# A change to a kernel

A Trainium2 kernel in raw Bass. Each change is traced through the code before it is run; then its result is given, and at the end why.

## The inputs

From the reference program:

~~~python
D_MODEL = 1024
BATCH = 1
SEQ = 512
DEPTH = 1
HEAD_DIM = 64
ATTN_PAIRS = ((128, 1), (512, 4), (2048, 16))
ATTN_GROUPS = 3
ATTN_HEADS_PER_GROUP = 8
ATTN_BLOCK = 64
ROPE_THETA = 10000.0
RET_HEADS = 8
RET_QK_DIM = 64
RET_V_DIM = 128
RET_CHUNK = 128
MOE_GROUPS = 8
MOE_EXPERTS_PER_GROUP = 8
MOE_N_EXPERTS = MOE_GROUPS * MOE_EXPERTS_PER_GROUP
MOE_TOP_K = 2
MOE_HIDDEN = 512
MOE_BLOCK = 128
NORM_EPS = 1e-6
ATTN_W = ATTN_GROUPS * ATTN_HEADS_PER_GROUP * HEAD_DIM
ATTN_OUT_W = ATTN_HEADS_PER_GROUP * HEAD_DIM
RET_QK_W = RET_HEADS * RET_QK_DIM
RET_V_W = RET_HEADS * RET_V_DIM
IN_SPLIT_POINTS = (ATTN_W, 2 * ATTN_W, 3 * ATTN_W,
                   3 * ATTN_W + RET_QK_W, 3 * ATTN_W + 2 * RET_QK_W,
                   3 * ATTN_W + 2 * RET_QK_W + RET_V_W,
                   3 * ATTN_W + 2 * RET_QK_W + 2 * RET_V_W)
IN_W = IN_SPLIT_POINTS[-1] + 2 * D_MODEL
DEPTH_2 = 2
D_MIX = D_MODEL
MLA_HEADS = 4
MLA_NOPE = 128
MLA_ROPE = 64
MLA_V = 128
def setup_inputs(seed=0):
    out = dict(first_inputs(seed))
    for name, value in second_inputs(seed + 1).items():
        if name != "x":
            out[name + "_2"] = value
    return out
def setup_inputs(seed=0):
    import zlib
    import numpy as np
    out = dict(_drawn_inputs(seed))
    spreads = {}
    factors = {'b_branch_gate': 5.31,
     'ret_gn_w': 2.783,
     'moe_b_group': 6.992,
     'moe_b_expert': 3.96,
     'norm_final_w': 2.682,
     'g_qn_2': 8.0,
     'g_kvn_2': 8.0,
     's_pool_2': 8.0,
     'b_mconv_2': 8.0,
     'b_i_2': 64.0,
     'g_mh_2': 8.0,
     'b_fconv_2': 8.0}
    for name, (base, spread) in spreads.items():
        noise = np.random.default_rng([zlib.crc32(name.encode()), seed]).standard_normal(out[name].shape)
        drawn = base * np.exp(spread * noise) if base else spread * noise
        out[name] = __import__('jax').numpy.asarray(drawn.astype(out[name].dtype))
    for name, factor in factors.items():
        out[name] = (out[name] * factor).astype(out[name].dtype)
    return out
~~~

## The kernel

This version passes the check below. Parts that the changes do not touch are left out, as marked.

~~~python
import numpy as np
import concourse.bass as bass
from concourse import mybir
from contextlib import ExitStack
f32 = mybir.dt.float32
i32 = mybir.dt.int32
ALU = mybir.AluOpType
ACT = mybir.ActivationFunctionType
AX = mybir.AxisListType
P = 128
S = 512
T = S // P
D = 1024
KT = D // P
EPS = 1e-6
# ... lines 16 to 69 left out
STEPS = ([("A", q, g, t) for q in range(4) for g in range(AG) for t in range(T)]
# ... lines 71 to 103 left out
def tile(t, n=P):
    return slice(t * n, (t + 1) * n)
# ... lines 106 to 120 left out
def persistent(arena):
    m = Mem()
    m.arena = arena
    sp = Space(arena)
    m.h = sp(T, D)
    m.aT = sp(KT, S)
# ... lines 127 to 129 left out
def mixer_memory(arena):
    m = persistent(arena)
    sp = Space(arena, m.free)
# ... lines 133 to 138 left out
    m.gnw, m.gate_b, m.half = sp(D), sp(16), sp(1)
# ... lines 140 to 193 left out
def sp_first(sp, A, m, G):
    w_in = A["w_in"][0].rearrange("(k p) n -> p k n", p=P)
    for c in range(NSLOT):
        for src, n, dst in MLOADS[c]:
            sp.dma_start(m.ring[c][:, :, dst:dst + n], w_in[:, :, src:src + n])\
              .then_inc(G[f"w_in{c}"], 16)
def sp_mixer(sp, A, m, G):
    need = Need(sp)
    w_in = A["w_in"][0].rearrange("(k p) n -> p k n", p=P)
    for c, parts in enumerate(MLOADS):
# ... lines 204 to 207 left out
        for src, n, dst in parts:
            sp.dma_start(m.ring[c % NSLOT][:, :, dst:dst + n], w_in[:, :, src:src + n])\
# ... lines 210 to 218 left out
def pe_mixer(nc, pe, m, G, banks):
    need = Need(pe)
    for s in range(NSTEP):
        if s < NPROJ:
            kind, a, b, t = STEPS[s]
# ... lines 224 to 227 left out
            for k in range(KT):
                if kind == "G":
                    ins = pe.matmul(banks[s % 2][:, :], w[:, k, tile(b)], m.aT[:, k, :],
                                    start=(k == 0), stop=(k == KT - 1))
                else:
                    ins = pe.matmul(banks[s % 2][:, 0:CW], m.aT[:, k, tile(t)], w[:, k, :],
# ... lines 234 to 266 left out
        if u and u[0] == "att":
# ... lines 268 to 271 left out
            def turn(i):
# ... lines 273 to 277 left out
            turn(0)
            for i in range(len(chunks)):
                if i + 1 < len(chunks):
                    turn(i + 1)
# ... lines 282 to 303 left out
def act_mixer(nc, act, A, m, G, banks):
    need = Need(act)
    step = Tick(act, G["act_step"])
    for s in range(NSTEP):
        if s < NPROJ:
            kind, a, b, t = STEPS[s]
            bank = banks[s % 2]
            need(G["proj_done"], s + 1)
            if kind in ("A", "R1"):
                need(G["rope_read"], ropes_to(s))
            if kind == "A":
                need(G["pv_done"], 8 * (a - 1))
                act.activation(m.v[a % 2][:, t, b, :], bank[:, 2 * HP2:3 * HP2], ACT.Copy)\
                   .then_inc(G["proj_read"], 1)
            if kind == "R1":
                need(G["ro_done"], 2 * (a - 1))
                act.activation(m.rv[a % 2][:, t, tile(0)], bank[:, 2 * P:3 * P], ACT.Copy)\
                   .then_inc(G["proj_read"], 1)
            if kind == "R2":
                need(G["ry_ready"], 2 * (a - 1))
                act.activation(m.rv[a % 2][:, t, tile(1)], bank[:, 0:P], ACT.Copy)
                act.activation(m.rg[a % 2][:, t, :], bank[:, P:3 * P], ACT.Silu)\
                   .then_inc(G["proj_read"], 1)
            if kind == "G":
                j = 2 * a + b
                need(G["smalls_in"], 32)
                act.activation(m.gates[:, j, :], bank[:, :], ACT.Sigmoid, bias=m.gate_b[:, j:j + 1])\
                   .then_inc(G["proj_read"], 1)
        if s - 1 in ROPES:
            n = ROPES.index(s - 1)
            kind, a, b, t = STEPS[s - 1]
            need(G["t_done"], n + 1)
            src = banks[2][:, 0:2 * P].rearrange("p (i c) -> p i c", i=2)
            if kind == "A":
                need(G["s_done"], 8 * (a - 1))
                dst = m.qk[a % 2][:, b, :, tile(t)]
            else:
                need(G["rs_done"], 8 * (a - 1))
                dst = m.rqk[a % 2][:, :, tile(t)]
            act.activation(dst, src, ACT.Copy).then_inc(G["qk_ready"], 1)
        u = UNITS.get(s - 1)
        if u and u[0] == "att":
# ... lines 346 to 348 left out
            for i, ch in enumerate(att_chunks(u[3])):
                need(G["pt_done"], n0 + i + 1)
                act.activation(m.pt[:, 4 * i * P:(4 * i + len(ch)) * P],
                               banks[6 + (n0 + i) % 2][:, 0:P * len(ch)], ACT.Copy)\
                   .then_inc(G["pt_ready"], 1)
        u = UNITS.get(s)
        if u and u[0] == "att":
# ... lines 356 to 358 left out
            act.activation(m.ssb[a % 2][:, 0:n], m.ssb[a % 2][:, 0:n], ACT.Exp, scale=HD ** -0.5,
                           bias=m.negm[a % 2], accum_out=m.den[a % 2]).then_inc(G["exp_done"], 1)
        u = UNITS.get(s + 1)
        if u and u[0] == "ret":
# ... lines 363 to 365 left out
            for i in range(2):
                act.activation(m.e12[:, i, :], m.tabs[:, i, :], ACT.Exp, scale=m.lg[:, i, r:r + 1])\
                   .then_inc(G["e_ready"], 1)
def dve_mixer(nc, dve, m, G, banks):
# ... lines 370 to 389 left out
    for sn in range(NSTEP):
# ... lines 391 to 404 left out
        if u and u[0] == "att":
# ... lines 406 to 410 left out
            for g in range(AG):
# ... lines 412 to 414 left out
                k = step(dve.tensor_tensor_reduce(
                    out=m.ssb[a % 2][:, at:at + n], in0=banks[3 + g][:, 0:n],
                    in1=m.masks[:, g, c0:c0 + n], scale=1.0, scalar=-3.0e38, op0=ALU.add,
# ... lines 418 to 420 left out
                    in1=m.masks[:, g, c0:c0 + n], scale=1.0, scalar=-3.0e38, op0=ALU.add,
# ... lines 422 to 450 left out
        if u and u[0] == "ret":
# ... lines 452 to 461 left out
                    step(ins)
            ins.then_inc(G["var_ready"], 1)
            step.wait(step.n)
            dve.wait_ge(G["var_ready"], r + 1)
            need(G["rstd_ready"], r + 1)
            need(G["ry_ready"], r)
            for t in range(T):
                ins = dve.tensor_scalar(m.rn[:, t, :], banks[7][:, tile(t)], m.bmv[:, t, 0:1],
                                        m.rstd[:, t:t + 1], ALU.subtract, ALU.mult)
                if t < T - 1:
                    step(ins)
            ins.then_inc(G["rn_ready"], 1)
def pool_mixer(nc, pool, A, m, G):
    need = Need(pool)
    step = Tick(pool, G["pool_step"])
    pool.memset(m.half, -0.5).then_inc(G["pool_step"], 1)
    step.n += 1
    for s in range(NSTEP):
        if s < NPROJ and s in ROPES:
            n = ROPES.index(s)
            need(G["rope_read"], n + 1)
            need(G["t_done"], n - 1)
            pool.tensor_tensor(m.rot[n % 2], m.ra[n % 2].rearrange("p a b c -> p (a b c)"),
                               m.rb[n % 2].rearrange("p a b c -> p (a b c)"), ALU.add)\
                .then_inc(G["rot_ready"], 1)
        u = UNITS.get(s + 1)
        if u and u[0] == "ret":
            r = RET_UNITS.index(u)
            need(G["e_ready"], 2 * (r + 1))
            need(G["sd_ready"], 4 * (r - 1))
            step.wait(step(pool.tensor_tensor(m.dt[r % 2], m.e12[:, 0, :], m.e12[:, 1, :], ALU.mult)))
            pool.tensor_tensor(m.dt[r % 2], m.dt[r % 2], m.tabs[:, 2, :], ALU.add)\
                .then_inc(G["dt_ready"], 1)
        u = UNITS.get(s - 1)
        if u and u[0] == "ret":
            r, (_, hp, k, _) = RET_UNITS.index(u), u
            need(G["var_ready"], r + 1)
            step.wait(step(pool.tensor_scalar(m.rstd, m.bmv[:, :, 1], EPS, None, ALU.add)))
            pool.tensor_tensor(m.rstd, m.rstd, m.half.broadcast_to([P, T]), ALU.pow)\
                .then_inc(G["rstd_ready"], 1)
            need(G["rn_ready"], r + 1)
            need(G["proj_read"], 48 + 8 * (hp + 1))
            need(G["smalls_in"], 32)
            step.wait(step(pool.tensor_tensor(m.rn2, m.rn, m.rg[hp % 2][:, :, tile(k)], ALU.mult)))
            w = m.gnw[:, tile(r)].unsqueeze(1).broadcast_to([P, T, RV])
            pool.tensor_tensor(m.y_ret[:, :, tile(r)], m.rn2, w, ALU.mult).then_inc(G["ry_ready"], 1)
def mixer_block(nc, m, G, banks, A):
    with nc.Block() as block:
        @block.sync
        def _(sp):
            consts = A["consts"]
            cols, _ = const_columns()
            def table(dst, name, sem):
                a, n = cols[name]
                sp.dma_start(dst, consts[:, a:a + n]).then_inc(G[sem], 16)
            for i, name in enumerate(("ret_decay_fwd", "ret_decay_bwd")):
                sp.dma_start(m.decay[:, i, :], A[name][0].partition_broadcast(P)).then_inc(G["tables_in"], 16)
            sp.dma_start(m.trig, consts[:, cols["cos"][0]:cols["cos"][0] + 3 * T * HD // 2])\
              .then_inc(G["tables_in"], 16)
            sp.dma_start(m.tabs.rearrange("p a b -> p (a b)"),
                         consts[:, cols["fwd"][0]:cols["fwd"][0] + 3 * WB]).then_inc(G["tables_in"], 16)
            sp_first(sp, A, m, G)
            sp.dma_start(m.masks.rearrange("p a b -> p (a b)"),
                         consts[:, cols["mask0"][0]:cols["mask0"][0] + 3 * WB]).then_inc(G["mask_in"], 16)
            sp.dma_start(m.gnw, A["ret_gn_w"][0].partition_broadcast(P)).then_inc(G["smalls_in"], 16)
            sp.dma_start(m.gate_b, A["b_branch_gate"][0].rearrange("(a p) -> p a", p=P),
                         allow_slow_non_contiguous=True).then_inc(G["smalls_in"], 16)
            sp_mixer(sp, A, m, G)
        @block.tensor
        def _(pe):
            pe_mixer(nc, pe, m, G, banks)
        @block.scalar
        def _(act):
            act.wait_ge(G["lg_half"], 1)
            act.activation(m.ls[:, 1, :], m.ls[:, 0, :], ACT.Exp).then_inc(G["lg_half"], 1)
            act_mixer(nc, act, A, m, G, banks)
        @block.vector
        def _(dve):
            dve_mixer(nc, dve, m, G, banks)
        @block.gpsimd
# ... lines 542 to 561 stand in the diff
            sp.dma_start(m.nw, w.partition_broadcast(P)).then_inc(G["norm_w_in"], 16)
            if b is not None:
                sp.dma_start(m.nb, b.partition_broadcast(P)).then_inc(G["norm_w_in"], 16)
        @block.scalar
        def _(act):
            for t in range(T):
# ... lines 568 to 606 stand in the diff
                        dve.bn_stats(m.nst[:, t, 6 * i:6 * i + 6], m.h[:, t, 512 * i:512 * i + 512])\
# ... lines 608 to 637 stand in the diff
                ins.then_inc(G["turned"], 1)
MERGE_SEMS = ["y_turned", "yT_ready", "branch_done", "gated", "mT_ready", "mix_done", "mix_added",
              "x_again"] + [f"merge_in{i}" for i in range(NSLOT)]
def merge_memory(m):
    at = m.rqk_at
    m.yT = Space(m.arena, at)(12, S)
    m.g1 = [Space(m.arena, m.dt_at + 2 * S * i)(2, S) for i in range(2)]
    m.mring = [Space(m.arena, m.ring_at + KT * CW * i)(12, 256) for i in range(NSLOT)]
    m.mT = m.aT
def merge_block(nc, m, G, banks, A):
    merge_memory(m)
    with nc.Block() as block:
        @block.sync
        def _(sp):
            wa = A["w_attn_branch"][0].rearrange("(k p) n -> p k n", p=P)
            wr = A["w_ret_branch"][0].rearrange("(k p) n -> p k n", p=P)
            wo = A["w_out"][0].rearrange("(k p) n -> p k n", p=P)
            for c in range(8):
                if 3 <= c < 7:
                    sp.wait_ge(G["branch_done"], 4 * (c - 3 + 1))
                if c == 7:
                    sp.wait_ge(G["mix_done"], T)
                cs = slice(256 * (c % 4), 256 * (c % 4) + 256)
                if c < 4:
                    sp.dma_start(m.mring[c % 3][:, 0:4, :], wa[:, :, cs]).then_inc(G[f"merge_in{c % 3}"], 16)
                    sp.dma_start(m.mring[c % 3][:, 4:12, :], wr[:, :, cs]).then_inc(G[f"merge_in{c % 3}"], 16)
                else:
                    sp.dma_start(m.mring[c % 3][:, 0:8, :], wo[:, :, cs]).then_inc(G[f"merge_in{c % 3}"], 16)
            sp.dma_start(m.h, A["x"][0].rearrange("(t p) n -> p t n", p=P)).then_inc(G["x_again"], 16)
        def slot_in(c):
            return 16 * sum(2 if i < 4 else 1 for i in range(c % 3, c + 1, 3))
        @block.tensor
        def _(pe):
            for i in range(3 * T):
                t, k = i // 3, i % 3
                if i >= 4:
                    pe.wait_ge(G["yT_ready"], i - 3)
                src = m.y_att[:, t, :] if k == 0 else m.y_ret[:, t, 512 * (k - 1):512 * k]
                for j in range(4):
                    ins = pe.transpose(banks[i % 4][:, tile(j)], src[:, tile(j)], m.ident)
                ins.then_inc(G["y_turned"], 1)
            for j in range(KT):
                c = j // 2
                pe.wait_ge(G[f"merge_in{c % 3}"], slot_in(c))
                pe.wait_ge(G["yT_ready"], 3 * T)
                for i, (k0, k1) in enumerate(((0, 4), (4, 12))):
                    if j >= 2:
                        pe.wait_ge(G["gated"], 2 * (j - 2) + i + 1)
                    for k in range(k0, k1):
                        ins = pe.matmul(banks[2 * (j % 2) + i][:, :], m.mring[c % 3][:, k, tile(j % 2)],
                                        m.yT[:, k, :], start=(k == k0), stop=(k == k1 - 1))
                    ins.then_inc(G["branch_done"], 1)
            for n in range(4 * T):
                c, t = n // T, n % T
                pe.wait_ge(G[f"merge_in{(4 + c) % 3}"], slot_in(4 + c))
                pe.wait_ge(G["mT_ready"], KT)
                if n >= 4:
                    pe.wait_ge(G["mix_added"], n - 3)
                for k in range(KT):
                    ins = pe.matmul(banks[4 + n % 4][:, 0:256], m.mT[:, k, tile(t)],
                                    m.mring[(4 + c) % 3][:, k, :], start=(k == 0), stop=(k == KT - 1))
                ins.then_inc(G["mix_done"], 1)
        @block.scalar
        def _(act):
            for i in range(3 * T):
                t, k = i // 3, i % 3
                act.wait_ge(G["y_turned"], i + 1)
                act.activation(m.yT[:, 4 * k:4 * k + 4, tile(t)],
                               banks[i % 4][:, :].rearrange("p (a c) -> p a c", a=4), ACT.Copy)\
                   .then_inc(G["yT_ready"], 1)
        @block.vector
        def _(dve):
            for j in range(KT):
                for i in range(2):
                    dve.wait_ge(G["branch_done"], 2 * j + i + 1)
                    if j >= 2:
                        dve.wait_ge(G["mT_ready"], j - 1)
                    dve.tensor_tensor(m.g1[j % 2][:, i, :], banks[2 * (j % 2) + i][:, :],
                                      m.gates[:, KT * i + j, :], ALU.mult).then_inc(G["gated"], 1)
            dve.wait_ge(G["x_again"], 16)
# ... lines 718 to 732 left out
FF = 512
# ... lines 734 to 740 left out
def moe_memory(arena):
    m = persistent(arena)
    sp = Space(arena, m.free)
    m.hn = sp(T, D)
# ... lines 745 to 748 left out
    m.before, m.ones = sp(P), sp(P)
# ... lines 750 to 765 left out
    m.G = sp(T, P)
# ... lines 767 to 776 left out
def router_block(nc, m, G, banks, A, eb_dram, y_slots):
    cols, _ = const_columns()
    consts = A["consts"]
    with nc.Block() as block:
        @block.sync
        def _(sp):
            def load(dst, src, slow=False):
                sp.dma_start(dst, src, allow_slow_non_contiguous=True).then_inc(G["rw_in"], 16)
# ... lines 785 to 788 left out
            for dst, name in ((m.iota, "iota"), (m.before, "before"), (m.ones, "ones"), (m.piota, "piota")):
                load(dst, consts[:, cols[name][0]:cols[name][0] + cols[name][1]])
# ... lines 791 to 796 left out
        def _(pe):
            pe.wait_ge(G["rw_in"], 128)
            for t in range(T):
                for k in range(KT):
                    ins = pe.matmul(banks[t][:, 0:NG + NE], m.aT[:, k, tile(t)], m.rw[:, k, :],
# ... lines 802 to 827 left out
        def _(dve):
# ... lines 829 to 850 left out
            step(dve.tensor_tensor(m.r8[0], gl, over(gmax, 8), ALU.subtract))
# ... lines 852 to 862 left out
            do(dve.tensor_tensor(m.r1[2], m2, m1, ALU.subtract))
# ... lines 864 to 888 left out
            do(dve.tensor_tensor(m.e64[3], m.e64[2], m.e64[1], ALU.subtract))
# ... lines 890 to 900 left out
            do(dve.scalar_tensor_tensor(ost, ost, float(MAIN - 1), eid, ALU.add, ALU.subtract))
# ... lines 902 to 915 left out
def moe_block(nc, m, G, banks, A, y_slots):
    w1, w3, w2 = A["moe_w1"][0], A["moe_w3"][0], A["moe_w2"][0]
    NIT = NE // 4
    turned = banks[2][:, :].rearrange("p (f c) -> p f c", f=FF // P)
# ... lines 920 to 928 left out
    with nc.Block() as block:
# ... lines 930 to 1028 left out
        def _(act):
# ... lines 1030 to 1032 left out
            def xt_copy(n):
                for d in range(2):
                    act.wait_ge(G["gather_done"], n + d + 1)
                    act.activation(m.xt[:, 4 * d:4 * d + 4, :],
                                   banks[5 + d][:, :].rearrange("p (a c) -> p a c", a=4), ACT.Copy)\
                       .then_inc(G["xt_ready"], 1)
            xt_copy(0)
            with act.Fori(0, NIT) as i:
                for pr in range(2):
# ... lines 1042 to 1044 left out
                    act.activation(m.ht, turned[:, :, 0:2 * CAP], ACT.Copy)\
# ... lines 1046 to 1053 left out
            with act.If(n > 0):
                with act.Fori(0, n) as j:
                    act.wait_ge(G["ov_gathered"], j + 1)
                    act.activation(m.xt[:, :, 0:CAP],
                                   banks[5][:, 0:KT * CAP].rearrange("p (a c) -> p a c", a=KT), ACT.Copy)\
# ... lines 1059 to 1062 left out
                    act.activation(m.ht[:, :, 0:CAP],
                                   turned[:, :, 0:CAP], ACT.Copy)\
# ... lines 1065 to 1134 left out
L2 = 2
# ... lines 1136 to 1138 left out
XH, XD = 4, 64
DFF = 2816
NJ = DFF // P
ALPHA = (2 * L2) ** 0.25
LN_EPS = 1e-5
# ... lines 1144 to 1147 left out
def layer_memory(arena):
    m = persistent(arena)
    sp = Space(arena, m.free)
# ... lines 1151 to 1156 left out
    sp.at = m.norm_at + 8300
# ... lines 1158 to 1207 left out
    m.mixT = m.aT
# ... lines 1209 to 1229 left out
        self.G, self.eng, self.layer, self.seen = G, eng, layer, {}
# ... lines 1231 to 1280 left out
def layer_mixer_block(nc, m, G, banks, A, l, own_counts):
# ... lines 1282 to 1288 left out
    with nc.Block() as block:
        @block.sync
        def _(sp):
            need = At(G, sp, l)
            w = A["w_in_2"][l].rearrange("(k p) n -> p k n", p=P)
            def load(name, dst, src):
                sp.dma_start(dst, src, allow_slow_non_contiguous=True).then_inc(G[name], 16)
# ... lines 1296 to 1304 left out
            for dst, name in ((m.wp, "w_pool_2"), (m.wmq, "w_mq_2"), (m.wmk, "w_mk_2")):
                load("l_small", dst, A[name][l].rearrange("(a b) c d -> (b c) a d", b=2))
# ... lines 1307 to 1319 left out
        def _(pe):
# ... lines 1321 to 1331 left out
            for t in range(T):
                group(t, [(m.aT[:, k, tile(t)], s0[:, k, 0:QL]) for k in ks],
                      banks[t % 2][:, 0:QL], [("lw_in0", 16)])
            for t in range(T):
                group(4 + t, [(m.aT[:, k, tile(t)], s1[:, k, 0:328]) for k in ks],
                      banks[t % 2][:, 0:328], [("lw_in1", 32)])
            for t in range(T):
                group(8 + t, [(m.aT[:, k, tile(t)], s2[:, k, 0:256]) for k in ks],
                      banks[t % 2][:, 0:256], [("lw_in2", 16)])
            for j in range(2):
                group(12 + j, [(s2[:, k, 256 + P * j:256 + P * j + P], m.aT[:, k, :]) for k in ks],
                      banks[j][:, :])
            for t in range(T):
                group(14 + t, [(m.aT[:, k, tile(t)], s0[:, k, :]) for k in ks],
# ... lines 1346 to 1479 left out
        def _(act):
            need = At(G, act, l)
            for n in range(18):
                bank = banks[n % 2]
                need("l_proj", n + 1)
                if n < 8:
                    t, i = n % 4, n // 4
                    c0, width, lat = ((0, QL, QL), (QL, 328, KL))[i]
                    act.activation(m.raw[:, t, c0:c0 + width], bank[:, 0:width], ACT.Copy)
                    need("l_read", n - 1)
                    act.activation(m.wt[n % 2][:, 0:lat], bank[:, 0:lat], ACT.Square,
                                   accum_out=m.ssq[:, i, t:t + 1]).then_inc(G["l_read"], 1)
                elif n < 12:
                    act.activation(m.xp[:, n - 8, :], bank[:, 0:256], ACT.Copy).then_inc(G["l_read"], 1)
                elif n < 14:
                    act.activation(m.xq[:, n - 12, 3:], bank[:, :], ACT.Copy).then_inc(G["l_read"], 1)
                else:
                    t = n - 14
                    act.activation(m.vx[:, t, :, 0:XD], bank[:, 0:256].rearrange("p (h d) -> p h d", h=XH),
                                   ACT.Copy)
# ... lines 1500 to 1502 left out
            for pr in range(2):
                need("l_pool", pr + 1)
                act.activation(m.yp[:, pr, :], banks[6 + pr][:, :], ACT.Copy).then_inc(G["l_poolr"], 1)
            need("l_small", LAYER_COUNTS["l_small"])
            for pr in range(2):
                need("l_pw", pr + 1)
                act.activation(m.mixT[:, 4 + pr, :], banks[6 + pr][:, :], ACT.Copy,
                               scale=m.spool[:, pr:pr + 1]).then_inc(G["l_pmix"], 1)
            for n in range(22, 26):
                need("l_proj", n + 1)
                act.activation(m.vt[:, n - 22, :], banks[n % 2][:, :], ACT.Copy).then_inc(G["l_read"], 1)
            for t in range(T):
                need("l_qturn", t + 1)
                act.activation(m.qpT[:, :, tile(t)],
                               banks[4 + t % 2][:, 0:256].rearrange("p (a c) -> p a c", a=2), ACT.Copy)\
                   .then_inc(G["l_qT"], 1)
            for n in range(26, 34):
                need("l_proj", n + 1)
                dst = m.knT[:, n - 26, :] if n < 30 else m.qnT[:, n - 30, :]
                act.activation(dst, banks[n % 2][:, :], ACT.Copy).then_inc(G["l_read"], 1)
# ... lines 1523 to 1525 left out
            for y in range(4):
                need("l_mqk", y + 1)
                act.activation((m.mqT, m.mkT)[y % 2][:, y // 2, :], banks[6 + y % 2][:, :], ACT.Copy,
                               scale=1.0 if y % 2 == 0 else XD ** -0.5).then_inc(G["l_mqkr"], 1)
            need("l_gate", 2)
            act.activation(m.g[11], m.g[10], ACT.Exp, scale=-1.0).then_inc(G["l_gexp"], 1)
            for n in range(17):
                if n >= 1:
# ... lines 1534 to 1536 left out
                    act.activation(m.pt[:, 0:P * (t + 1)], banks[6][:, 0:P * (t + 1)], ACT.Copy)\
                       .then_inc(G["l_ptr"], 1)
                if n < 16:
# ... lines 1540 to 1542 left out
                    act.activation(x, x, ACT.Exp, scale=(MN + RP) ** -0.5, bias=m.negm[n % 2],
# ... lines 1544 to 1546 left out
                    act.activation(x, x, ACT.Exp, scale=-1.0).then_inc(G["l_we"], 1)
            for x in range(8):
                t, k = x % 4, 4 if x < 4 else 2
                need("l_ret", x + 1)
                act.activation(m.mixT[:, 0:4, tile(t)] if x < 4 else m.mixT[:, 6:8, tile(t)],
                               banks[4 + x % 2][:, 0:P * k].rearrange("p (a c) -> p a c", a=k), ACT.Copy)\
                   .then_inc(G["l_retr"], 1)
        @block.gpsimd
        def _(pool):
# ... lines 1556 to 1561 left out
            for i, width in enumerate((QL, KL)):
                need("l_read", 4 * i + 4)
                own.do(pool.tensor_scalar(m.rs1[:, i, :], m.ssq[:, i, :], 1.0 / width, EPS, ALU.mult, ALU.add))
                pool.tensor_tensor(m.rs2[:, i, :], m.rs1[:, i, :], m.nhalf2.broadcast_to([P, T]), ALU.pow)\
# ... lines 1566 to 1581 left out
            own.do(pool.tensor_scalar(m.st[2], m.st[1], 1.0 / XD, LN_EPS, ALU.mult, ALU.add))
            pool.tensor_tensor(m.st[2], m.st[2], m.nhalf2.broadcast_to([P, T * XH]), ALU.pow)\
                .then_inc(G["l_rs"], 1)
        @block.vector
        def _(dve):
# ... lines 1587 to 1628 left out
            dve.tensor_tensor(a, gi, b, ALU.subtract).then_inc(G["l_a"], 1)
# ... lines 1630 to 1653 left out
            for n in range(18):
                if n < 16:
# ... lines 1656 to 1660 left out
                    own.do(dve.tensor_tensor_reduce(
                        out=m.ssb[n % 2][:, 0:w], in0=banks[4 + n % 2][:, 0:w], in1=m.causal[:, c0:c0 + w],
                        scale=1.0, scalar=-3.0e38, op0=ALU.add, op1=ALU.max, accum_out=m.mx[n % 2]))
# ... lines 1664 to 1669 left out
                    dve.tensor_scalar(m.wt[n % 2][:, 0:S - P * st], banks[3][:, P * st:],
                                      a[:, st, h:h + 1], 0.0, ALU.subtract, ALU.max)\
# ... lines 1672 to 1703 left out
            own.do(dve.tensor_tensor(m.hm, m.hm, wide(m.st[0]), ALU.subtract))
# ... lines 1705 to 1710 left out
def ffn_loads(A, m, l):
# ... lines 1712 to 1714 left out
    for c in range(17):
# ... lines 1716 to 1720 left out
        else:
            k = 4 * (c - 11)
            n = min(4, NJ - k)
            v = m.slots[s][:, 0:n * D].rearrange("p (k n) -> p k n", k=n)
# ... lines 1725 to 1728 left out
def layer_out_block(nc, m, G, banks, A, l):
    with nc.Block() as block:
        @block.sync
        def _(sp):
            need = At(G, sp, l)
            loads = ffn_loads(A, m, l)
            for c in range(3):
                need("l_out", 4 * c)
                for dst, src in loads[c]:
                    sp.dma_start(dst, src).then_inc(G[f"f_in{(c + 2) % 3}"], 16)
# ... lines 1739 to 1758 left out
def ffn_block(nc, m, G, banks, A, l):
    def slot(c):
        return (c + 2) % 3
    with nc.Block() as block:
        @block.sync
        def _(sp):
            need = At(G, sp, l)
            loads = ffn_loads(A, m, l)
            for c in range(3, 17):
# ... lines 1768 to 1771 left out
                    need("f_down_k", 4 * (p - 11) + 4)
                for dst, src in loads[c]:
                    sp.dma_start(dst, src).then_inc(G[f"f_in{slot(c)}"], 16)
        @block.tensor
        def _(pe):
            need = At(G, pe, l)
            for j in range(NJ):
                c = j // 2
                need(f"f_in{slot(c)}", ffn_in(c))
                w = slot_view(m, slot(c))
                for half, name, free in ((1, "f_g", "f_gcopy"), (0, "f_a", "f_hid")):
                    need(free, j - 1)
                    for k in range(KT):
                        c0 = 256 * half + P * (j % 2)
                        ins = pe.matmul(banks[2 * (j % 2) + half][:, :], w[:, k, c0:c0 + P], m.aT[:, k, :],
                                        start=(k == 0), stop=(k == KT - 1))
                    ins.then_inc(G[name], 1)
            for k in range(NJ):
                c = 11 + k // 4
                need(f"f_in{slot(c)}", ffn_in(c))
                need("f_hid", k + 1)
                v = m.slots[slot(c)].rearrange("p (k n) -> p k n", n=D)
                for t in (2, 3, 0, 1):
                    for half in range(2):
                        if k == 0 and t == 0:
                            need("f_hid", NJ)
                        ins = pe.matmul(banks[2 * t + half][:, :], m.hidT[:, k, tile(t)],
                                        v[:, k % 4, 512 * half:512 * half + 512],
                                        start=(k == 0), stop=(k == NJ - 1))
                        if k == NJ - 1:
                            ins.then_inc(G["f_down"], 1)
                if k < NJ - 1:
                    ins.then_inc(G["f_down_k"], 1)
        @block.scalar
        def _(act):
            need = At(G, act, l)
            for j in range(NJ + 1):
                if j < NJ:
                    need("f_g", j + 1)
                    need("f_conv", j - 1)
                    act.activation(m.gp[j % 2][:, 2:], banks[2 * (j % 2) + 1][:, :], ACT.Copy)\
                       .then_inc(G["f_gcopy"], 1)
                if j:
                    need("f_conv", j)
                    need("f_hid", j - 2)
                    act.activation(m.gs[(j - 1) % 2], m.gconv[(j - 1) % 2], ACT.Silu).then_inc(G["f_silu"], 1)
        @block.gpsimd
        def _(pool):
            for i in range(2):
                ins = pool.memset(m.gp[i][:, 0:2], 0.0)
            ins.then_inc(G["f_zero"], 1)
        @block.vector
        def _(dve):
            need = At(G, dve, l)
            own = Own(dve, G["l_dve"], G["own_counts"])
            need("f_zero", 1)
            for j in range(NJ + 1):
                if j < NJ:
                    gc, gp = m.gconv[j % 2], m.gp[j % 2]
                    need("f_gcopy", j + 1)
                    need("f_silu", j - 1)
                    own.do(dve.tensor_scalar(gc, gp[:, 0:S], m.wf[:, j, 0:1], m.wf[:, j, 3:4], ALU.mult, ALU.add))
                    own.do(dve.scalar_tensor_tensor(gc, gp[:, 1:1 + S], m.wf[:, j, 1:2], gc, ALU.mult, ALU.add))
                    dve.scalar_tensor_tensor(gc, gp[:, 2:2 + S], m.wf[:, j, 2:3], gc, ALU.mult, ALU.add)\
                       .then_inc(G["f_conv"], 1)
                if j:
                    i = j - 1
                    need("f_a", i + 1)
                    need("f_silu", i + 1)
                    dve.tensor_tensor(m.hidT[:, i, :], banks[2 * (i % 2)][:, :], m.gs[i % 2], ALU.mult)\
                       .then_inc(G["f_hid"], 1)
            for n, t, half in [(i, (2, 3, 0, 1)[i // 2], i % 2) for i in range(8)]:
                need("f_down", n + 1)
                x = m.h[:, t, 512 * half:512 * half + 512]
                dve.scalar_tensor_tensor(x, x, ALPHA, banks[2 * t + half][:, :], ALU.mult, ALU.add)\
                   .then_inc(G["f_out"], 1)
INPUTS = None
def program(nc, A, outs, stop=None, start=0):
    ctx = ExitStack()
    with ctx:
# ... lines 1852 to 1858 stand in the diff
            norm_views(m, m.ring_at)
            load_x(nc, m, G, A)
            norm_block(nc, m, G, banks, 0, "rms", m.ns, A["norm_mix_w"][0])
            if stop == "n0":
                return dbg(nc, G, outs, m.aT)
            mixer_block(nc, m, G, banks, A)
            if stop == "mix":
                return dbg(nc, G, outs, m.y_att, m.y_ret)
            merge_block(nc, m, G, banks, A)
            if stop == "merge":
                return dbg(nc, G, outs, m.h)
            give_back(nc, G, own)
        if start <= 1:
            own = take(nc, G, ROUTER_SEMS + MOE_SEMS + COMB_SEMS)
            m = moe_memory(arena)
            norm_views(m, m.norm_at)
            if start == 1:
                load_x(nc, m, G, A)
            eb_dram = nc.dram_tensor("further_experts", (1, MORE), i32, kind="Internal").ap()
            y_slots = nc.dram_tensor("y_slots", ((MAIN + MORE) * 2 * CAP, 512), f32, kind="Internal").ap()
            norm_block(nc, m, G, banks, 1 - start, "rms", m.hn, A["norm_moe_w"][0])
            router_block(nc, m, G, banks, A, eb_dram, y_slots)
            moe_block(nc, m, G, banks, A, y_slots)
            combine_block(nc, m, G, banks, y_slots)
            if stop == "moe":
                return dbg(nc, G, outs, m.h)
            give_back(nc, G, own)
        m = layer_memory(arena)
        norm_views(m, m.norm_at)
        v = 2 - start
        for n in list(LAYER_COUNTS) + STEPS2:
            G[n] = ctx.enter_context(nc.semaphore(n))
        G["own_counts"] = {}
# ... lines 1892 to 1898 stand in the diff
        for l in range(L2):
            layer_mixer_block(nc, m, G, banks, A, l, G["own_counts"])
            if stop == "mx":
                return dbg(nc, G, outs, m.mixT)
            layer_out_block(nc, m, G, banks, A, l)
            norm_block(nc, m, G, banks, v + 1 + 2 * l, "ln", m.h, A["ln1_g_2"][l], A["ln1_b_2"][l],
                       LN_EPS, 1 + 2 * l)
            if stop == "l1":
# ... lines 1907 to 1913 stand in the diff
            @block.sync
            def _(sp):
                sp.dma_start(outs[0][0].rearrange("(t p) n -> p t n", p=P), m.h).then_inc(G["sent"], 16)
                sp.wait_ge(G["sent"], 16)
def take(nc, G, names):
    own = ExitStack()
    for n in names:
        G[n] = own.enter_context(nc.semaphore(n))
    return own, names
def give_back(nc, G, taken):
    own, names = taken
    with nc.Block() as block:
        @block.gpsimd
        def _(pool):
            for n in names:
                pool.sem_clear(G[n])
    own.close()
def load_x(nc, m, G, A):
    with nc.Block() as block:
        @block.sync
        def _(sp):
            sp.dma_start(m.h, A["x"][0].rearrange("(t p) n -> p t n", p=P)).then_inc(G["x_in"], 16)
            sp.dma_start(m.ident, A["consts"][:, 0:P]).then_inc(G["x_in"], 16)
            sp.wait_ge(G["x_in"], 32)
def later_block(nc, m, G, A):
    cols, _ = const_columns()
    at = {}
    n = 0
    for k, x in later_constants().items():
        at[k] = slice(n, n + x.shape[1])
        n += x.shape[1]
    with nc.Block() as block:
        @block.sync
        def _(sp):
            c2 = A["consts2"]
            c = cols["cos"][0]
            for dst, src in ((m.trig, A["consts"][:, c:c + 3 * T * HD // 2]), (m.causal, c2[:, at["causal"]]),
                             (m.upto, c2[:, at["upto"]]), (m.ones, c2[:, at["ones2"]]),
                             (m.band.rearrange("p a b -> p (a b)"), c2[:, at["band"]]),
                             (m.sel.rearrange("p a b -> p (a b)"), c2[:, at["sel"]])):
                sp.dma_start(dst, src).then_inc(G["later_in"], 16)
            sp.wait_ge(G["later_in"], 16 * 6)
def dbg(nc, G, outs, *views):
    with nc.Block() as block:
        @block.sync
        def _(sp):
            n = 0
            for o, v in zip(outs[1:], views):
                fl = v.rearrange("p a b -> p (a b)")
                sp.dma_start(o[:, 0:fl.shape[1]], fl).then_inc(G["dbg"], 16)
                n += 16
            sp.wait_ge(G["dbg"], n)
def host_layout(inputs):
    a = {k: np.ascontiguousarray(v) for k, v in inputs.items()}
    def cols(x):
        n, f = x.shape[1:]
        return np.ascontiguousarray(x.reshape(-1, n, f // P, P).transpose(0, 3, 2, 1))
    a["gain_cols"] = np.concatenate([cols(a["g_qn_2"][:, None])[..., 0], cols(a["g_kvn_2"][:, None])[..., 0]], 2)
    a["gate_bias"] = np.concatenate([a["b_i_2"], a["b_f_2"]], 1)
    a["mconv_cols"] = cols(np.concatenate([a["w_mconv_2"], a["b_mconv_2"][:, None]], 1))
    a["fconv_cols"] = cols(np.concatenate([a["w_fconv_2"], a["b_fconv_2"][:, None]], 1))
    a["s_pool_cols"] = cols(a["s_pool_2"][:, None])[..., 0]
    for k in ("g_qn_2", "g_kvn_2", "b_i_2", "b_f_2", "w_mconv_2", "b_mconv_2", "w_fconv_2", "b_fconv_2", "s_pool_2"):
        del a[k]
    a["consts"] = np.concatenate(list(constants().values()), axis=1)
    a["consts2"] = np.concatenate(list(later_constants().values()), axis=1)
    return a
def kernel(**inputs):
    import concourse.bacc as bacc
    from concourse.bass_utils import run_bass_kernel_spmd
    nc = bacc.Bacc("TRN2", target_bir_lowering=False, num_devices=1)
    a = host_layout(inputs)
    A = {k: nc.dram_tensor("in_" + k, v.shape, f32, kind="ExternalInput").ap() for k, v in a.items()}
    out = nc.dram_tensor("out", (1, S, D), f32, kind="ExternalOutput").ap()
    program(nc, A, [out])
    r = run_bass_kernel_spmd(nc, [{"in_" + k: v for k, v in a.items()}], core_ids=[0])
    return r.results[0]["out"]
~~~

## The check

Each version is built for the chip and then run in the instruction-level simulator with its race detector on. The run must end, and the outputs must be finite and agree with the reference within bounds. A version can fail by a data race, a semaphore race, a deadlock, NaN or inf, wrong values, a read of memory that it has not written, or a refusal by the build. The simulator fills memory that was never written with NaN and refuses most reads of bytes that still belong to an earlier tile.

## Change 1, to the kernel above

~~~diff
--- before.py
+++ after.py
@@ -542,20 +542,23 @@
         def _(pool):
             pool.wait_ge(G["tables_in"], 64)
             pool_mixer(nc, pool, A, m, G)
-NORM_SEMS = ["norm_w_in", "stat_ready", "norm_rstd", "scaled", "norm_out", "turned", "aT_ready", "norm_step", "norm_pool_step"]
+NORM_SEMS = ["norm_w_in", "stat_ready", "norm_pow", "norm_rstd", "scaled", "norm_half", "norm_out", "turned", "aT_ready", "norm_step"]
 def norm_views(m, at):
     sp = Space(m.arena, at)
     m.nw, m.nb = sp(D), sp(D)
     m.nj = sp(2, D)
     m.nss, m.nrs, m.nt = sp(T), sp(T), sp(T)
     m.nst, m.nmv = sp(T, 12), sp(T, 2)
-    m.nhalf = sp(1)
     m.ns = sp(T, D)
     m.after_norm = sp.at
-def norm_block(nc, m, G, banks, v, kind, dst, w, b=None, eps=EPS, nln=0):
+def norm_block(nc, m, G, banks, v, kind, dst, w, b=None, eps=EPS, nln=0, turn=True):
     n_in = G["norm_w_at"]
     ndma = 1 + (b is not None)
     G["norm_w_at"] = n_in + 16 * ndma
+    nt = G["norm_turns"]
+    if turn:
+        G["norm_turns"] += 1
+    d0 = G["dve_at"]
     with nc.Block() as block:
         @block.sync
         def _(sp):
@@ -568,39 +571,35 @@
                 if kind == "rms":
                     if t >= 2:
                         act.wait_ge(G["stat_ready"], T * v + t - 1)
-                    act.activation(m.nj[:, t % 2, :], m.h[:, t, :], ACT.Square,
+                    act.activation(m.nj[:, t % 2, :], m.h[:, t, :], ACT.Square, scale=D ** -0.5,
                                    accum_out=m.nss[:, t:t + 1]).then_inc(G["stat_ready"], 1)
-            for i in range(2 * T):
-                act.wait_ge(G["turned"], 2 * T * v + i + 1)
-                act.activation(m.aT[:, 4 * (i % 2):4 * (i % 2) + 4, tile(i // 2)],
-                               banks[i % 4][:, :].rearrange("p (a c) -> p a c", a=4), ACT.Copy)\
-                   .then_inc(G["aT_ready"], 1)
+            if kind == "ln":
+                for t in range(T):
+                    act.wait_ge(G["norm_rstd"], T * nln + t + 1)
+                    act.activation(m.ns[:, t, :], m.h[:, t, :], ACT.Identity, scale=m.nrs[:, t:t + 1],
+                                   bias=m.nt[:, t:t + 1]).then_inc(G["scaled"], 1)
+            if turn:
+                for i in range(2 * T):
+                    act.wait_ge(G["turned"], 2 * T * nt + i + 1)
+                    act.activation(m.aT[:, 4 * (i % 2):4 * (i % 2) + 4, tile(i // 2)],
+                                   banks[i % 4][:, :].rearrange("p (a c) -> p a c", a=4), ACT.Copy)\
+                       .then_inc(G["aT_ready"], 1)
         @block.gpsimd
         def _(pool):
-            pool.memset(m.nhalf, -0.5).then_inc(G["norm_pool_step"], 1)
-            n = G["pool_at"] + 1
-            pool.wait_ge(G["norm_pool_step"], n)
             for t in range(T):
                 pool.wait_ge(G["stat_ready"], T * v + t + 1)
-                if kind == "rms":
-                    ins = pool.tensor_scalar(m.nt[:, t:t + 1], m.nss[:, t:t + 1], 1.0 / D, eps, ALU.mult, ALU.add)
-                else:
-                    ins = pool.tensor_scalar(m.nt[:, t:t + 1], m.nmv[:, t, 1:2], eps, None, ALU.add)
-                ins.then_inc(G["norm_pool_step"], 1)
-                n += 1
-                pool.wait_ge(G["norm_pool_step"], n)
-                pool.tensor_tensor(m.nrs[:, t:t + 1], m.nt[:, t:t + 1], m.nhalf, ALU.pow)\
-                    .then_inc(G["norm_rstd"], 1)
+                mean_square = m.nss[:, t:t + 1] if kind == "rms" else m.nmv[:, t, 1:2]
+                pool.tensor_scalar(m.nrs[:, t:t + 1], mean_square, eps, -0.5, ALU.add, ALU.pow)\
+                    .then_inc(G["norm_pow"], 1)
             if kind == "ln":
                 for t in range(T):
-                    pool.wait_ge(G["scaled"], T * nln + t + 1)
+                    pool.wait_ge(G["norm_half"], T * nln + t + 1)
                     pool.wait_ge(G["norm_w_in"], n_in + 16 * ndma)
-                    pool.tensor_tensor(dst[:, t, :], m.ns[:, t, :], m.nb, ALU.add)\
+                    pool.tensor_tensor(dst[:, t, D // 2:], m.nj[:, t % 2, D // 2:], m.nb[:, D // 2:], ALU.add)\
                         .then_inc(G["norm_out"], 1)
-            G["pool_at"] = n
         @block.vector
         def _(dve):
-            n = G["dve_at"]
+            n = d0
             if kind == "ln":
                 for t in range(T):
                     for i in range(2):
@@ -608,30 +607,40 @@
                            .then_inc(G["norm_step"], 1)
                     n += 2
                 for t in range(T):
-                    dve.wait_ge(G["norm_step"], n - 2 * (T - 1 - t))
+                    dve.wait_ge(G["norm_step"], d0 + 2 * (t + 1))
                     dve.bn_aggr(m.nmv[:, t, :], m.nst[:, t, :]).then_inc(G["stat_ready"], 1)
+                for t in range(T):
+                    dve.wait_ge(G["norm_pow"], T * v + t + 1)
+                    dve.scalar_tensor_tensor(m.nt[:, t:t + 1], m.nmv[:, t, 0:1], -1.0, m.nrs[:, t:t + 1],
+                                             ALU.mult, ALU.mult).then_inc(G["norm_rstd"], 1)
             dve.wait_ge(G["norm_w_in"], n_in + 16 * ndma)
             for t in range(T):
-                dve.wait_ge(G["norm_rstd"], T * v + t + 1)
                 if kind == "rms":
+                    dve.wait_ge(G["norm_pow"], T * v + t + 1)
                     dve.scalar_tensor_tensor(dst[:, t, :], m.h[:, t, :], m.nrs[:, t:t + 1], m.nw,
-                                             ALU.mult, ALU.mult).then_inc(G["norm_out"], 1)
+                                             ALU.mult, ALU.mult).then_inc(G["norm_out"], 2)
                 else:
-                    dve.tensor_scalar(m.nj[:, t % 2, :], m.h[:, t, :], m.nmv[:, t, 0:1],
-                                      m.nrs[:, t:t + 1], ALU.subtract, ALU.mult)\
+                    dve.wait_ge(G["scaled"], T * nln + t + 1)
+                    if t >= 2:
+                        dve.wait_ge(G["norm_out"], 2 * T * v + 2 * (t - 1))
+                    dve.tensor_tensor(m.nj[:, t % 2, D // 2:], m.ns[:, t, D // 2:], m.nw[:, D // 2:], ALU.mult)\
+                       .then_inc(G["norm_half"], 1)
+                    dve.tensor_tensor(m.nj[:, t % 2, 0:D // 2], m.ns[:, t, 0:D // 2], m.nw[:, 0:D // 2], ALU.mult)\
                        .then_inc(G["norm_step"], 1)
                     n += 1
                     dve.wait_ge(G["norm_step"], n)
-                    dve.tensor_tensor(m.ns[:, t, :], m.nj[:, t % 2, :], m.nw, ALU.mult)\
-                       .then_inc(G["scaled"], 1)
+                    dve.tensor_tensor(dst[:, t, 0:D // 2], m.nj[:, t % 2, 0:D // 2], m.nb[:, 0:D // 2], ALU.add)\
+                       .then_inc(G["norm_out"], 1)
             G["dve_at"] = n
         @block.tensor
         def _(pe):
+            if not turn:
+                return
             for i in range(2 * T):
                 t = i // 2
-                pe.wait_ge(G["norm_out"], T * v + t + 1)
+                pe.wait_ge(G["norm_out"], 2 * T * v + 2 * (t + 1))
                 if i >= 4:
-                    pe.wait_ge(G["aT_ready"], 2 * T * v + i - 3)
+                    pe.wait_ge(G["aT_ready"], 2 * T * nt + i - 3)
                 for j in range(4):
                     ins = pe.transpose(banks[i % 4][:, tile(j)], dst[:, t, tile(4 * (i % 2) + j)],
                                        m.ident)
@@ -1852,7 +1861,7 @@
         arena = ctx.enter_context(nc.sbuf_tensor("arena", [P, ARENA], f32))
         banks = [ctx.enter_context(nc.psum_tensor(f"bank{i}", [P, 512], f32)) for i in range(8)]
         G = {n: ctx.enter_context(nc.semaphore(n)) for n in NORM_SEMS + ["x_in", "dbg", "later_in", "sent"]}
-        G["norm_w_at"] = G["pool_at"] = G["dve_at"] = 0
+        G["norm_w_at"] = G["norm_turns"] = G["dve_at"] = 0
         if start == 0:
             own = take(nc, G, MIXER_SEMS + MERGE_SEMS)
             m = mixer_memory(arena)
@@ -1892,7 +1901,7 @@
         if start == 2:
             load_x(nc, m, G, A)
         else:
-            norm_block(nc, m, G, banks, v, "rms", m.h, A["norm_final_w"])
+            norm_block(nc, m, G, banks, v, "rms", m.h, A["norm_final_w"], turn=False)
             v += 1
         later_block(nc, m, G, A)
         norm_block(nc, m, G, banks, v, "ln", m.h, A["ln0_g_2"], A["ln0_b_2"], LN_EPS, 0)
@@ -1907,7 +1916,7 @@
                 return dbg(nc, G, outs, m.h, m.ya)
             ffn_block(nc, m, G, banks, A, l)
             norm_block(nc, m, G, banks, v + 2 + 2 * l, "ln", m.h, A["ln2_g_2"][l], A["ln2_b_2"][l],
-                       LN_EPS, 2 + 2 * l)
+                       LN_EPS, 2 + 2 * l, turn=l < L2 - 1)
             if stop == "l2":
                 return dbg(nc, G, outs, m.h)
         with nc.Block() as block:
~~~

### Trace

1. The hunks in diff order:
- `NORM_SEMS`: adds `norm_pow` and `norm_half`, drops `norm_pool_step`.
- `norm_views`: drops `m.nhalf`.
- `norm_block` signature: adds `turn`, the Python counter `G["norm_turns"]` and `d0`.
- ACT: Square gains `scale=D ** -0.5`. A new Identity pass for "ln" writes `m.ns` and increments `scaled`. The aT copies are counted by `nt` and guarded by `turn`.
- Pool: one `tensor_scalar` (add, pow) replaces memset, add and pow. For "ln", Pool now adds the bias to columns 512..1023 only, from `m.nj`.
- DVE: new `m.nt` product incrementing `norm_rstd`; half products into `m.nj`; the low half's bias add; `norm_out` incremented by 2 for "rms" and by 1 for "ln".
- PE: returns if not `turn`; waits `norm_out` at doubled counts and `aT_ready` by `nt`.
- `program`: counter initialisation, and `turn=False` for the final rms and the last ln2.

2. Space. `norm_views` now takes nw+nb 2048, nj 2048, three T vectors 12, nst 48, nmv 8 and ns 4096, which makes 8260 floats. The later layout starts at `m.norm_at + 8300`, so the views fit.

3. Statistics for "rms". Square with scale 1/32 accumulates sum(h²)/1024, which is the mean square. Pool then computes (x + eps)^-0.5 in one op with two immediates, on [P,1] SBUF operands. `nss[t]` comes from ACT under `stat_ready >= T*v + t + 1`. With v=0 the waits are 1..4, and four ACT increments meet them. The old memset and its wait disappear together with the only printed use of `nhalf`. This part closes.

4. Statistics for "ln". `bn_stats` adds two per t, and the new wait `d0 + 2 * (t + 1)` gives d0+2, d0+4, d0+6, d0+8: the same values as the old `n - 2 * (T - 1 - t)`, where n was d0+8. `bn_aggr` raises `stat_ready`, Pool raises `norm_pow`, and DVE computes -mean*rstd into `m.nt`. DVE's read of its own `nmv` is ordered by way of Pool, since `norm_pow` follows `stat_ready`. The count for `norm_pow` is T*v, with four increments per call of either kind. It closes.

5. ACT Identity. It waits `norm_rstd >= T*nln + t + 1`; only "ln" calls increment that semaphore, four each. `nrs` is ordered transitively through DVE's wait on `norm_pow`. The result is h*rstd - mean*rstd, which is correct. Could the in-place write of `dst = m.h` overtake ACT's read of `m.h[:, t, :]`? DVE waits `scaled` for t first, and Pool waits `norm_half`, which DVE raises after `scaled`. No overtaking here.

6. Turn counting. The norms before the mixer and before the MoE take nt=0 and 1, the final rms takes none, and ln0 takes nt=2. `turned` and `aT_ready` rise by 8 per turning call, matching `2 * T * nt`. Calls without a turn still raise `norm_out` by 8, matching `2 * T * v`. "rms" gives 2 per t from DVE alone, so wait value 2Tv+2 means t=0 is finished. It closes for "rms".

7. `norm_out` for "ln". Two engines increment it, one each per t.
- Pool: `pool.tensor_tensor(dst[:, t, D // 2:], ...).then_inc(G["norm_out"], 1)`.
- DVE: `dve.tensor_tensor(dst[:, t, 0:D // 2], ...).then_inc(G["norm_out"], 1)`.
- PE: `pe.wait_ge(G["norm_out"], 2 * T * v + 2 * (t + 1))`.

Does the value 2 above the base imply both halves of t=0? Take the base as B = 8v. DVE at t=0 waits `scaled`, forms both products, waits on its own step and raises `norm_out` to B+1. At t=1 DVE's only foreign wait is `scaled`, because the guard is `if t >= 2`. Its second add raises the count to B+2. Nothing in that path waits for Pool's add at t=0. Hence B+2 can be met by DVE(0)+DVE(1), by DVE(0)+Pool(0), or by Pool(0)+Pool(1), since Pool needs only `norm_half` for t=1, raised before DVE's own low-half work of t=1.

8. What a mixed count releases. For i=1, t=0, PE transposes `dst[:, 0, tile(4..7)]`, columns 512..1023, written by Pool. If DVE supplied both increments, PE reads them unordered against Pool's write. The Trainium skill's architecture overview states that engines run in parallel and synchronize only through semaphores, so no queue order between Pool and DVE closes this. For the last trip, t=3, the wait is B+8, the full total, so that one is sound; t=1 (B+4) and t=2 (B+6) depend on how far DVE may lead.

9. Buffer reuse. At t=2 DVE waits `2 * T * v + 2 * (t - 1)` = B+2 and then overwrites `m.nj[0, 512:]`, which Pool reads at t=0. The same mix DVE(0)+DVE(1) meets B+2 before Pool has read. So this wait is ambiguous too, and it cannot serve to bound DVE's lead.

10. Do durations hide it? DVE does three half-width ops per t and Pool one, so Pool will probably finish t=0 before DVE reaches its second add. The observed order may therefore give right values. The fault is not one of the executed order, however: two unordered increments can satisfy one wait. Nor does `norm_w_in` order them, as both engines wait on it separately.

11. Remaining places. `norm_half` is raised by DVE alone and `scaled` by ACT alone, so both are sound. The low-half product and its add are separated by `dve.wait_ge(G["norm_step"], n)`. `norm_step` is DVE-only. `aT` is not read after the calls that skip the turn: the final rms is followed by ln0, which turns, and the last ln2 is followed by the output DMA. Any use of `norm_pool_step` or `pool_at` in unprinted blocks cannot be judged.

12. Weighing. The rms calls look sound, so the run should reach ln0. There the waits on `norm_out` by PE and by DVE at t=2 admit increments from different engines on every schedule, which a race detector flags as a semaphore race whatever the timing. The underlying overlaps on `m.h` and `m.nj` give wrong values only on some schedules, so they rank second. The forecast is a semaphore race in the first "ln" call.

Verdict before the run: it fails with a semaphore race (chance of passing: 7 in 100).

### Result

The version was refused by the build.

~~~text
AssertionError: tensor_scalar on nc.gpsimd: op0=add and op1=pow must each be one of bypass, add, subtract, mult, max, min, is_equal, is_gt, is_ge, is_le, is_lt, the Pool engine's TENSOR_SCALAR op set (neuron-cc: NCC_IXCG966 "Instruction engine check failed (Pool)"; a bit-vector op pair is a Vector-engine-only form there, NCC_IBIR766). not_equal and the bit-vector ops run on nc.vector.tensor_scalar; divide, pow, mod and abs_max on neither engine's tensor_scalar
  line 1997, in kernel: program(nc, A, [out])
  line 1870, in program: norm_block(nc, m, G, banks, 0, "rms", m.ns, A["norm_mix_w"][0])
  line 587, in norm_block: @block.gpsimd
  line 592, in _: pool.tensor_scalar(m.nrs[:, t:t + 1], mean_square, eps, -0.5, ALU.add, ALU.pow)\
~~~

## Trying a fix

The build refuses `pool.tensor_scalar(m.nrs[:, t:t + 1], mean_square, eps, -0.5, ALU.add, ALU.pow)`, line 592 of `norm_block`, reached from the first rms call at line 1870. The message lists what both operations of a Pool `tensor_scalar` may be; `add` is listed and `pow` is not, and it adds that `pow` fits neither engine's `tensor_scalar`. Moving the line to DVE therefore does not help. The change set this off by folding the old add and the `tensor_tensor` power into one instruction. A repair can supply the power as a `tensor_tensor`, which Pool ran before, with -0.5 held in SBUF, and a wait between the add and the power. The sum can stand in `m.nrs` itself. No other printed `tensor_scalar` uses `pow`; the other powers are `tensor_tensor`.

~~~diff
--- before.py
+++ after.py
@@ -543,5 +543,5 @@
             pool.wait_ge(G["tables_in"], 64)
             pool_mixer(nc, pool, A, m, G)
-NORM_SEMS = ["norm_w_in", "stat_ready", "norm_pow", "norm_rstd", "scaled", "norm_half", "norm_out", "turned", "aT_ready", "norm_step"]
+NORM_SEMS = ["norm_w_in", "stat_ready", "norm_pow", "norm_rstd", "scaled", "norm_half", "norm_out", "turned", "aT_ready", "norm_step", "norm_pool_step"]
 def norm_views(m, at):
     sp = Space(m.arena, at)
@@ -550,4 +550,5 @@
     m.nss, m.nrs, m.nt = sp(T), sp(T), sp(T)
     m.nst, m.nmv = sp(T, 12), sp(T, 2)
+    m.nhalf = sp(1)
     m.ns = sp(T, D)
     m.after_norm = sp.at
@@ -587,9 +588,17 @@
         @block.gpsimd
         def _(pool):
+            pool.memset(m.nhalf, -0.5).then_inc(G["norm_pool_step"], 1)
+            n = G["pool_at"] + 1
+            pool.wait_ge(G["norm_pool_step"], n)
             for t in range(T):
                 pool.wait_ge(G["stat_ready"], T * v + t + 1)
                 mean_square = m.nss[:, t:t + 1] if kind == "rms" else m.nmv[:, t, 1:2]
-                pool.tensor_scalar(m.nrs[:, t:t + 1], mean_square, eps, -0.5, ALU.add, ALU.pow)\
+                pool.tensor_scalar(m.nrs[:, t:t + 1], mean_square, eps, None, ALU.add)\
+                    .then_inc(G["norm_pool_step"], 1)
+                n += 1
+                pool.wait_ge(G["norm_pool_step"], n)
+                pool.tensor_tensor(m.nrs[:, t:t + 1], m.nrs[:, t:t + 1], m.nhalf, ALU.pow)\
                     .then_inc(G["norm_pow"], 1)
+            G["pool_at"] = n
             if kind == "ln":
                 for t in range(T):
@@ -1862,5 +1871,5 @@
         banks = [ctx.enter_context(nc.psum_tensor(f"bank{i}", [P, 512], f32)) for i in range(8)]
         G = {n: ctx.enter_context(nc.semaphore(n)) for n in NORM_SEMS + ["x_in", "dbg", "later_in", "sent"]}
-        G["norm_w_at"] = G["norm_turns"] = G["dve_at"] = 0
+        G["norm_w_at"] = G["norm_turns"] = G["pool_at"] = G["dve_at"] = 0
         if start == 0:
             own = take(nc, G, MIXER_SEMS + MERGE_SEMS)
~~~

The add and the power become two forms that Pool ran before. Each call raises `norm_pool_step` by 5, as `pool_at` counts, and `nhalf` makes the views 8261 floats, within 8300. The build should pass. The hidden fault of steps 7 and 9 remains: in an "ln" call two DVE increments of `norm_out` can stand in for the one Pool owes. A semaphore race there is the likely end. Chance of passing: 7 in 100.

The patched version failed with a semaphore race.

~~~text
SemaphoreRace: DVE (I-6644) increments semaphore 106:norm_out from 27 to 28 and is not ordered after PE (I-6660)'s wait for it >= 26, which can be met by Pool (I-6598) (incremented it to 25) and also by this update: on hardware the wait may pass after either.
~~~

### A second try, on top of the first

The first try's cause was right: the build passes, and the fault of steps 7 to 9 that it hid now shows. In ln0, v is 3, so `norm_out` starts at 24, and PE's wait for t=0 is 24 + 2 = 26. That wait needs DVE's low half and Pool's high half of t=0. Pool raised the count to 25. DVE (I-6644) raised it from 27 to 28 with nothing ordering it after PE's wait or after Pool's adds, so its increment could also have met the 26. DVE's own wait at t=2, `2 * T * v + 2 * (t - 1)`, has the same slip before it overwrites `m.nj`. Each engine gets its own count: DVE raises `norm_out` by 2 in both kinds, Pool raises `norm_high`, and PE waits for both. DVE's reuse of `m.nj` waits for `norm_high` alone.

~~~diff
--- before.py
+++ after.py
@@ -543,5 +543,5 @@
             pool.wait_ge(G["tables_in"], 64)
             pool_mixer(nc, pool, A, m, G)
-NORM_SEMS = ["norm_w_in", "stat_ready", "norm_pow", "norm_rstd", "scaled", "norm_half", "norm_out", "turned", "aT_ready", "norm_step", "norm_pool_step"]
+NORM_SEMS = ["norm_w_in", "stat_ready", "norm_pow", "norm_rstd", "scaled", "norm_half", "norm_out", "norm_high", "turned", "aT_ready", "norm_step", "norm_pool_step"]
 def norm_views(m, at):
     sp = Space(m.arena, at)
@@ -606,5 +606,5 @@
                     pool.wait_ge(G["norm_w_in"], n_in + 16 * ndma)
                     pool.tensor_tensor(dst[:, t, D // 2:], m.nj[:, t % 2, D // 2:], m.nb[:, D // 2:], ALU.add)\
-                        .then_inc(G["norm_out"], 1)
+                        .then_inc(G["norm_high"], 1)
         @block.vector
         def _(dve):
@@ -632,5 +632,5 @@
                     dve.wait_ge(G["scaled"], T * nln + t + 1)
                     if t >= 2:
-                        dve.wait_ge(G["norm_out"], 2 * T * v + 2 * (t - 1))
+                        dve.wait_ge(G["norm_high"], T * nln + t - 1)
                     dve.tensor_tensor(m.nj[:, t % 2, D // 2:], m.ns[:, t, D // 2:], m.nw[:, D // 2:], ALU.mult)\
                        .then_inc(G["norm_half"], 1)
@@ -640,5 +640,5 @@
                     dve.wait_ge(G["norm_step"], n)
                     dve.tensor_tensor(dst[:, t, 0:D // 2], m.nj[:, t % 2, 0:D // 2], m.nb[:, 0:D // 2], ALU.add)\
-                       .then_inc(G["norm_out"], 1)
+                       .then_inc(G["norm_out"], 2)
             G["dve_at"] = n
         @block.tensor
@@ -649,4 +649,6 @@
                 t = i // 2
                 pe.wait_ge(G["norm_out"], 2 * T * v + 2 * (t + 1))
+                if kind == "ln":
+                    pe.wait_ge(G["norm_high"], T * nln + t + 1)
                 if i >= 4:
                     pe.wait_ge(G["aT_ready"], 2 * T * nt + i - 3)
~~~

Every count in `norm_block` now has a single engine raising it. `norm_out` still rises by 8 per call, and `norm_high` by 4 per "ln" call, which `T * nln` matches. At t=2 DVE waits for Pool's first add, which needs only `norm_half` from t=0, so no cycle arises. DVE's low half of `m.nj` is reused in its own order, with a `norm_step` wait between, as before the change. The remaining risk is a later block or the altered rounding. Chance of passing: 85 in 100.

The patched version passed the check.

The run confirms both patches together, though not on a chip. The first patch alone got past the build and then failed with the race; the second was run only on top of it. They cure both faults. The fold into one Pool instruction is given up, since the add, a wait and the power stand apart again. In the second forecast, "Every count in `norm_block` now has a single engine raising it" holds only within one call: across calls ACT raises `stat_ready` in "rms" and DVE raises it in "ln". "Needs only `norm_half`" omits `norm_w_in`.

## Why change 1 failed

The rule that decides comes from the build's message: `pow` is outside the op set of a Pool `tensor_scalar`. The old code kept its power in a `tensor_tensor`. The second fault's rule: an increment that a wait did not count, and that could stand in for one that it counted, must be ordered after that wait, or after the increments it counted. Before the change each call's `norm_out` had one engine, DVE for "rms" and Pool for "ln".

On a chip. The build refuses this version, so no program exists and nothing reaches a chip.

The trace in hindsight. Step 3 went wrong: "Pool then computes (x + eps)^-0.5 in one op with two immediates, on [P,1] SBUF operands", then "This part closes". It checked operands and wait counts, but assumed that `pow` is legal in Pool's `tensor_scalar`. The printed code gave a strong hint, though not the list: the removed lines, and Pool's `m.rstd` and `m.st[2]` code, each do a `tensor_scalar` with `add` or `mult`/`add`, then a `tensor_tensor` with `ALU.pow` against `m.nhalf`, `m.half` or `m.nhalf2`. The first two are filled with -0.5 in the printed lines; the line that fills `m.nhalf2` is left out. Step 4's "It closes" fails in the same way, since the "ln" calls use the same refused instruction; its wait counts hold.

Steps 7 to 9 found a real flaw in `norm_out`, and the first try's run bore out the PE wait of steps 7 and 8 in ln0. Step 12 forecast that race for the version as changed, where the build refusal came before any simulation; its "The rms calls look sound, so the run should reach ln0" fails with step 3. Once the refused instruction was replaced, the run did reach ln0.

In step 7, the aside that Pool(0)+Pool(1) can meet B+2 does not hold. Pool's add for t=1 waits for the second `norm_half`, which DVE raises with a product queued behind its low add of t=0, so DVE(0) has counted by then.

To carry over. When a change folds two Pool instructions into one `tensor_scalar`, check each op against the set that this instruction form takes on Pool; `pow` accepted in `tensor_tensor` does not carry over to `tensor_scalar`.
